# A change to a kernel

A Trainium2 kernel in raw Bass. Each change is traced through the code before it is run; then its result is given, and at the end why.

## The inputs

From the reference program:

~~~python
D_MODEL = 1024
BATCH = 1
SEQ = 1024
DEPTH = 1
D_MIX = D_MODEL
D_CONV = D_MIX // 2
N_CONV_HEADS = 8
CONV_WIDTH = 31
D_POOL = D_MIX - D_CONV
POOL_WINDOWS = (2, 4, 8, 16)
N_POOL_GROUPS = len(POOL_WINDOWS)
POOL_GROUP_DIM = D_POOL // N_POOL_GROUPS
D_IN = 2 * D_CONV + D_POOL
D_FF = 2816
FFN_CONV_WIDTH = 3
EPS = 1e-6
kernel_name = "hybrid_conformer_pool_convffn_block"
_drawn_inputs = setup_inputs
def setup_inputs(seed: int = 0) -> dict:
    key = jax.random.key(seed)
    ks = jax.random.split(key, 17)
    f32 = jnp.float32
    L = DEPTH
    def nrm(k, shape, scale):
        return jax.random.normal(k, shape, f32) * scale
    return {
        "x": jax.random.normal(ks[0], (BATCH, SEQ, D_MODEL), f32),
        "norm_mix_g": 1.0 + nrm(ks[1], (L, D_MODEL), 0.05),
        "w_in": nrm(ks[2], (L, D_MODEL, D_IN), D_MODEL ** -0.5),
        "conv_a_w": nrm(ks[3], (L, CONV_WIDTH, D_CONV), CONV_WIDTH ** -0.5),
        "conv_a_b": nrm(ks[4], (L, D_CONV), 0.02),
        "ln_a_g": 1.0 + nrm(ks[5], (L, D_CONV), 0.05),
        "ln_a_b": nrm(ks[6], (L, D_CONV), 0.02),
        "pool_w": nrm(ks[7], (L, N_POOL_GROUPS, POOL_GROUP_DIM, POOL_GROUP_DIM), POOL_GROUP_DIM ** -0.5),
        "pool_scale": 1.0 + nrm(ks[8], (L, D_POOL), 0.1),
        "w_out": nrm(ks[9], (L, D_MIX, D_MODEL), D_MIX ** -0.5),
        "norm_ffn_g": 1.0 + nrm(ks[10], (L, D_MODEL), 0.05),
        "w_up": nrm(ks[11], (L, D_MODEL, 2 * D_FF), D_MODEL ** -0.5),
        "conv_f_w": nrm(ks[12], (L, FFN_CONV_WIDTH, D_FF), FFN_CONV_WIDTH ** -0.5),
        "conv_f_b": nrm(ks[13], (L, D_FF), 0.02),
        "w_down": nrm(ks[14], (L, D_FF, D_MODEL), D_FF ** -0.5),
        "norm_final_g": 1.0 + nrm(ks[15], (D_MODEL,), 0.05),
    }
def setup_inputs(seed=0):
    import zlib
    import numpy as np
    out = dict(_drawn_inputs(seed))
    spreads = {}
    factors = {'conv_a_b': 3.925, 'ln_a_b': 7.258, 'conv_f_b': 6.64}
    for name, (base, spread) in spreads.items():
        noise = np.random.default_rng([zlib.crc32(name.encode()), seed]).standard_normal(out[name].shape)
        drawn = base * np.exp(spread * noise) if base else spread * noise
        out[name] = __import__('jax').numpy.asarray(drawn.astype(out[name].dtype))
    for name, factor in factors.items():
        out[name] = (out[name] * factor).astype(out[name].dtype)
    return out
~~~

## The kernel

This version passes the check below. Parts that the changes do not touch are left out, as marked.

~~~python
from contextlib import ExitStack
import concourse.bass as bass
from concourse import mybir
P = 128
BANK = 512
F32 = mybir.dt.float32
F32R = mybir.dt.float32r
ALU = mybir.AluOpType
ACT = mybir.ActivationFunctionType
def hybrid_block(nc, x, norm_mix_g, w_in, conv_a_w, conv_a_b, ln_a_g, ln_a_b, pool_w, pool_scale,
                 w_out, norm_ffn_g, w_up, conv_f_w, conv_f_b, w_down, norm_final_g, out):
    _, SEQ, D = x.shape
    DEPTH, TAPS, D_CONV = conv_a_w.shape
    GROUPS, GDIM = pool_w.shape[1:3]
    D_FF = w_down.shape[1]
    FTAPS = conv_f_w.shape[1]
    WINDOWS = (2, 4, 8, 16)
    EPS = 1e-6
    KT = D // P
    TT = SEQ // P
    HALF = SEQ // 2
    HT = TT // 2
# ... lines 23 to 26 left out
    assert DEPTH == 1 and SEQ == D == 2 * BANK and GDIM == P and GROUPS == CT == 4
# ... lines 28 to 112 left out
    def down_slot(m):
        return (m + 3) % 4
# ... lines 115 to 124 left out
    with ExitStack() as ctx:
        def sb(name, shape, dt=F32):
            return ctx.enter_context(nc.sbuf_tensor(name, shape, dt))
        def sem(name):
            return ctx.enter_context(nc.semaphore(name))
        ROWS = TAPS + 4
        BIAS, LN_G, LN_B, SCALE = range(TAPS, ROWS)
# ... lines 132 to 142 left out
        with ExitStack() as mixer:
            def early(name, shape, dt=F32):
                return mixer.enter_context(nc.sbuf_tensor(name, shape, dt))
            w_hi, w_lo = [], []
            for b in range(2):
                w_hi.append(early(f"w_hi{b}", [P, 2 * D], F32R))
                w_lo.append(early(f"w_lo{b}", [P, 2 * D], F32R))
# ... lines 150 to 152 left out
            gain = early("gain", [P, D])
            prod = early("prod", [P, RING, HALF])
            conv = early("conv", [P, 2, CT, HALF])
            w_hi.append(early("w_hi2", [P, 2 * D], F32R))
            w_lo.append(early("w_lo2", [P, 2 * D], F32R))
            tokens = shared("tokens", [P, GROUPS, SEQ], F32)
            w_hi.append(early("w_hi3", [P, 2 * D], F32R))
            w_lo.append(early("w_lo3", [P, 2 * D], F32R))
# ... lines 161 to 169 left out
        with nc.sbuf_tensor("last_hi", [P, SEQ], F32R) as last_hi:
            with nc.sbuf_tensor("unused", [P, SEQ], F32):
                with nc.sbuf_tensor("junk", [P, 2, SEQ], F32) as junk:
                    final_gain = shared("final_gain", [P, D], F32)
# ... lines 174 to 185 left out
        raw = sb("raw", [P, 2, 2 * D])
        x_sb = sb("x_sb", [P, TT, D])
# ... lines 188 to 197 left out
        IN, FFN, FINAL, LN = range(4)
        sumsq = sb("sumsq", [P, 3, TT])
        std = sb("std", [P, 4, TT])
        rstd = sb("rstd", [P, 4, TT])
# ... lines 202 to 215 left out
        def gate_raw(f):
            return raw[:, 1, 0:SEQ] if f == 1 else raw[:, 0, 0:SEQ]
        def value_raw(f):
            return raw[:, 1, SEQ:2 * SEQ] if f == 1 else raw[:, 0, SEQ:2 * SEQ]
        def factor_raw(f, k):
            low, high = slice(0, HALF), slice(HALF, SEQ)
# ... lines 222 to 224 left out
        def down_raw(q):
            return raw[:, 1, q * HALF:(q + 1) * HALF]
# ... lines 227 to 249 left out
        def part_operand(k):
            low, high = slice(0, HALF), slice(HALF, SEQ)
# ... lines 252 to 257 left out
        slot = [ctx.enter_context(nc.psum_tensor(f"slot{s}", [P, 2 * BANK], F32)) for s in range(4)]
        def slot_of(n):
            return slot[SLOT[n]]
# ... lines 261 to 268 left out
        stored = [sem(f"stored{b}") for b in range(4)]
# ... lines 270 to 277 left out
        squares_done = sem("squares_done")
        std_done = sem("std_done")
        rstd_done = sem("rstd_done")
# ... lines 281 to 315 left out
        x2_done = sem("x2_done")
# ... lines 317 to 319 left out
        value1_loaded = [sem(f"value1_loaded{a}") for a in range(2)]
        down_loaded = [sem(f"down_loaded{kk}") for kk in range(2)]
        part_factor = sem("part_factor")
        part_added = sem("part_added")
        a11_hi_done = sem("a11_hi_done")
        a11_ready = sem("a11_ready")
        odd_hi_done = sem("odd_hi_done")
        odd_ready = sem("odd_ready")
        d1_sum = sem("d1_sum")
        d2_sum = sem("d2_sum")
        d12_hi_done = sem("d12_hi_done")
        d12_ready = sem("d12_ready")
        d3_sum = sem("d3_sum")
        d3_hi_done = sem("d3_hi_done")
        d3_ready = sem("d3_ready")
        d4_sum = sem("d4_sum")
        d4_hi_done = sem("d4_hi_done")
        d4_ready = sem("d4_ready")
        final_gain_loaded = sem("final_gain_loaded")
        block_hi = sem("block_hi")
        block_lo = sem("block_lo")
        first_lo = sem("first_lo")
        factor_done = sem("factor_done")
        p1_copied = sem("p1_copied")
        sum_step = sem("sum_step")
        a22_copied = sem("a22_copied")
        a22_hi_done = sem("a22_hi_done")
        a22_ready = sem("a22_ready")
        s1_sum = sem("s1_sum")
        s1_hi_done = sem("s1_hi_done")
        s1_ready = sem("s1_ready")
        s2_sum = sem("s2_sum")
        s2_hi_done = sem("s2_hi_done")
        s2_ready = sem("s2_ready")
        s3_part = sem("s3_part")
        s3_sum = sem("s3_sum")
        s3_hi_done = sem("s3_hi_done")
        s3_ready = sem("s3_ready")
        s4_part = sem("s4_part")
        s4_sum = sem("s4_sum")
        s4_hi_done = sem("s4_hi_done")
# ... lines 361 to 369 stand in the diff
            ("t1", 0, 1), ("t1", 0, 0), ("t1", 1, 1), ("t1", 1, 0), ("t1", 2, 0), ("t1", 3, 0), ("t1", 2, 1),
            ("t1", 3, 1), ("t1", 4), ("t1", 5), ("t1", 6), ("t1", 7), ("diff", 0), ("ya", 0, 0), ("ya", 0, 1),
            ("diff", 1), ("yb", 0), ("ya", 0, 2), ("ya", 0, 3), ("yb", 1), ("diff", 2), ("diff", 3), ("yb", 2),
            ("yb", 3), ("t2", 0), ("t2", 1), ("ya", 1, 0), ("ya", 1, 1), ("ya", 1, 2), ("ya", 1, 3), ("t2", 2),
            ("t2", 3)]
        LO_PIECES = [
            ("t1", 1, 0), ("t1", 0, 0), ("t1", 2, 0), ("t1", 3, 0), ("t1", 0, 1), ("t1", 3, 1), ("t1", 1, 1),
            ("t1", 2, 1), ("t1", 4), ("t1", 5), ("t1", 6), ("t1", 7), ("diff", 0), ("ya", 0, 0), ("ya", 0, 1),
            ("diff", 1), ("yb", 0), ("ya", 0, 2), ("ya", 0, 3), ("yb", 1), ("diff", 2), ("diff", 3), ("yb", 2),
            ("yb", 3), ("t2", 0), ("t2", 1), ("ya", 1, 0), ("ya", 1, 1), ("ya", 1, 2), ("ya", 1, 3), ("t2", 2),
            ("t2", 3)]
        HI_DONE = {piece: n + 1 for n, piece in enumerate(HI_PIECES)}
        LO_DONE = {piece: n + 1 for n, piece in enumerate(LO_PIECES)}
        JOINED = {(0, 0): 1, (0, 1): 1, (1, 0): 2, (1, 1): 2, (2, 0): 3, (2, 1): 3, (3, 0): 4, (3, 1): 4}
        LIGHT = {(0, 0): 5, (0, 1): 20, (1, 0): 11, (2, 0): 11, (1, 1): 12, (3, 0): 10, (2, 1): 14, (3, 1): 14}
        FIRST_TAPS = [(0, 0), (0, 1), (1, 0), (1, 1), (2, 0), (2, 1), (3, 0), (3, 1)]
        PRODUCTS = [
            (0, 0, 2, 3), (0, 0, 1, 2), (0, 0, 3, 5), (0, 1, 1, 4), (0, 1, 5, 6), (0, 1, 9, 10), (0, 1, 7, 8),
            (0, 1, 4, 5), (0, 1, 6, 7), (0, 1, 10, 11), (0, 1, 8, 9), (0, 1, 13, 14), (0, 1, 12, 13),
            (0, 1, 11, 12), (0, 1, 15, 17), (1, 0, 2, 3), (1, 0, 1, 2), (0, 1, 14, 15), (0, 1, 17, 18),
            (1, 0, 3, 5), (1, 0, 7, 8), (1, 0, 5, 7), (0, 1, 18, 20), (1, 0, 8, 10), (1, 1, 2, 3), (1, 1, 1, 2),
            (2, 0, 1, 2), (1, 0, 10, 11), (2, 0, 4, 5), (2, 0, 3, 4), (2, 0, 2, 3), (1, 1, 3, 4), (2, 0, 5, 6),
            (2, 0, 7, 8), (2, 1, 1, 2), (2, 0, 8, 9), (2, 0, 6, 7), (1, 1, 5, 7), (2, 0, 10, 11), (1, 1, 4, 5),
            (2, 0, 9, 10), (3, 0, 2, 3), (3, 0, 1, 2), (3, 0, 3, 5), (1, 1, 7, 8), (3, 1, 1, 2), (3, 0, 7, 8),
            (3, 0, 5, 6), (1, 1, 8, 10), (3, 0, 6, 7), (3, 1, 3, 4), (3, 0, 9, 10), (3, 0, 8, 9), (3, 1, 2, 3),
            (2, 1, 3, 4), (2, 1, 2, 3), (1, 1, 10, 11), (2, 1, 5, 6), (3, 1, 4, 6), (1, 1, 11, 12), (2, 1, 8, 9),
            (3, 1, 6, 7), (2, 1, 4, 5), (3, 1, 7, 8), (2, 1, 9, 10), (2, 1, 6, 8), (2, 1, 10, 11), (3, 1, 8, 9),
            (2, 1, 11, 13), (3, 1, 9, 10), (2, 1, 13, 14), (3, 1, 10, 14)]
        ADDS = [
            (0, 0, 1, 5), (0, 1, 1, 14), (1, 0, 1, 2), (0, 1, 14, 15), (1, 0, 2, 3), (0, 1, 15, 16), (1, 0, 3, 4),
            (0, 1, 16, 17), (1, 0, 4, 5), (0, 1, 17, 18), (1, 0, 5, 6), (0, 1, 18, 19), (1, 0, 6, 8),
            (0, 1, 19, 20), (1, 0, 8, 9), (1, 1, 1, 2), (1, 0, 9, 10), (2, 0, 1, 2), (1, 0, 10, 11), (2, 0, 2, 3),
            (1, 1, 2, 3), (2, 0, 3, 5), (1, 1, 3, 4), (2, 0, 5, 8), (2, 1, 1, 2), (2, 0, 8, 9), (1, 1, 4, 5),
            (2, 0, 9, 10), (1, 1, 5, 7), (2, 0, 10, 11), (3, 0, 1, 5), (1, 1, 7, 8), (3, 0, 5, 7), (3, 1, 1, 2),
            (3, 0, 7, 9), (1, 1, 8, 9), (3, 0, 9, 10), (3, 1, 2, 4), (2, 1, 2, 3), (1, 1, 9, 10), (2, 1, 3, 4),
            (1, 1, 10, 12), (3, 1, 4, 5), (2, 1, 4, 5), (3, 1, 5, 6), (2, 1, 5, 6), (3, 1, 6, 8), (2, 1, 6, 11),
            (3, 1, 8, 9), (2, 1, 11, 12), (3, 1, 9, 12), (2, 1, 12, 14), (3, 1, 12, 14)]
        def counted(table):
            return {step: n + 1 for n, step in enumerate((j, h, s) for j, h, a, e in table for s in range(a, e))}
        first_count = {jh: n + 1 for n, jh in enumerate(FIRST_TAPS)}
        product_count = counted(PRODUCTS)
        add_count = counted(ADDS)
        in_order = [step for step, n in sorted(product_count.items(), key=lambda item: item[1])]
        conv_sum = {jh: slot[CONV_SLOT][:, b * HALF:(b + 1) * HALF]
# ... lines 414 to 431 left out
        def half_of(buf, columns, t):
            if columns:
                return buf.rearrange("p (k n) -> p k n", k=KT)[:, :, t * P:(t + 1) * P]
            return buf[:, t * D:(t + 1) * D]
# ... lines 436 to 443 left out
        def tile_of(m):
            q = m - HT
            return q, slice(m * P, (m + 1) * P), slice(q * P, (q + 1) * P)
        def psum_half(n, b):
            return slot_of(n)[:, b * BANK:(b + 1) * BANK].rearrange("p (k n) -> p k n", k=HT)
        block = ctx.enter_context(nc.Block())
        @block.sync
        def _(sp):
            def load_x(m):
                sp.dma_start(x_sb[:, m, :], x_rows[:, m, :]).then_inc(x_loaded[m], 16)
            def load_gain(src):
                sp.dma_start(gain[:, :], src.broadcast_to([P, D])).then_inc(gain_loaded, 16)
            def load_unit(q):
                if q >= 2 + POOL_UNITS:
                    sp.wait_ge(lo_done, 2 * (q - 2 - POOL_UNITS) + 2)
                elif q >= 2:
                    sp.wait_ge(lo_pool_done, half_count(q - 2, 1))
# ... lines 461 to 464 left out
                sp.dma_start(whole(raw[:, q % 2, :], q < U_OUT), src).then_inc(raw_loaded[q % 2], 16)
            def load_half(q, t):
                at = IN_COLS[q] + t * P
                sp.dma_start(half_of(raw[:, q, :], True, t), w_in_v[:, :, at:at + P]).then_inc(half_loaded[2 * q + t], 16)
            def load_gate(f):
                if f > 1:
                    sp.wait_ge(block_lo, lo_count(BLOCK["up", 0 if f == 2 else f - 1, T4]))
                src = w_up_v[:, :, f * P:(f + 1) * P]
                sp.dma_start(gate_raw(f).rearrange("p (k n) -> p k n", k=KT), src)\
                  .then_inc(gate1_loaded if f == 1 else gate_loaded, 16)
            def load_value(f, a):
                if f > 1:
                    sp.wait_ge(block_lo, lo_count(BLOCK["up", 0 if f == 2 else f - 1, B22 if a else T3]))
                src = w_up_v[:, a * HT:(a + 1) * HT, D_FF + f * P:D_FF + (f + 1) * P]
                sp.dma_start(value_raw(f)[:, a * HALF:(a + 1) * HALF].rearrange("p (k n) -> p k n", k=HT), src)\
# ... lines 480 to 484 left out
            def load_down(i, kk):
# ... lines 486 to 489 left out
                sp.wait_ge(block_lo, lo_count(BLOCK[last_read]))
                sp.dma_start(raw[:, 1, kk * SEQ:(kk + 1) * SEQ], w_down_v[:, 2 * i + kk, :])\
                  .then_inc(down_loaded[kk], 16)
            sp.dma_start(gain_part[:, :], norm_mix_g.rearrange("a (p c) -> (a p) c", p=P)).then_inc(gain_part_loaded, 16)
# ... lines 494 to 503 left out
            def load_rows(dst, at, src):
                rows = src.rearrange("r (c p) -> (r c) p", p=P)
                n = rows.shape[0]
                sp.dma_start(dst[at:at + n, :], rows).then_inc(consts_loaded, 16)
                return at + n
            load_rows(head_rows, load_rows(head_rows, 0, conv_a_w[0]), conv_a_b)
            at = load_rows(rest_rows, load_rows(rest_rows, 0, conv_f_w[0]), conv_f_b)
            for v in (ln_a_g, ln_a_b, pool_scale):
                at = load_rows(rest_rows, at, v)
            sp.dma_start(pw_raw, pool_w_v).then_inc(pool_w_loaded, 16)
            for q in range(2, U_FFN):
                load_unit(q)
            sp.wait_ge(pe_done, J_POOL[-1] + 1)
            load_gain(norm_ffn_g)
            sp.wait_ge(lo_done, 2 * (U_FFN - POOL_UNITS) - 2)
            load_up(0)
            sp.wait_ge(lo_done, 2 * (U_FFN - POOL_UNITS))
            load_gate(1)
            load_value(1, 0)
            load_value(1, 1)
            for j in range(CT):
                for h in range(2):
                    sp.wait_ge(conv_done[h], JOINED[j, h])
                load_x(HT + j)
            load_up(2)
            load_down(0, 0)
            load_down(0, 1)
            for i in range(1, LAST):
                load_up(2 * i + 1)
                load_down(i, 0)
                load_down(i, 1)
                load_up(2 * i + 2)
            load_up(FT - 1)
            load_down(LAST, 0)
            load_down(LAST, 1)
            sp.wait_ge(pe_done, J["up", FT - 1, B22] + 1)
            sp.dma_start(final_gain[:, :], norm_final_g.rearrange("(a d) -> a d", a=1).broadcast_to([P, D]))\
              .then_inc(final_gain_loaded, 16)
            for m in range(TT - 1):
                if m in POOL_TILES:
                    sp.wait_ge(pool_out_ready, POOL_TILES.index(m) + 1)
                else:
                    sp.wait_ge(out_ready, out_count(m))
# ... lines 547 to 553 stand in the diff
                sp.wait_ge(stored[b], 16 * (3 if b == 3 else 2))
        @block.gpsimd
        def _(pool):
            nc.gpsimd.memset(ident[:, :], 0.0).then_inc(ident_ready, 1)
            pool.wait_ge(ident_ready, 1)
            nc.gpsimd.affine_select(out=ident[:, :], in_=ident[:, :], compare_op=ALU.not_equal, fill=1.0,
                                    base=0, pattern=[[-1, P]], channel_multiplier=1).then_inc(ident_ready, 1)
            nc.gpsimd.memset(eps[:, :], EPS).then_inc(small_ready, 1)
            for t in range(WINDOWS[-1]):
                nc.gpsimd.memset(inv_count[:, t:t + 1], 1.0 / (t + 1)).then_inc(small_ready, 1)
            def half_lo(q, t):
                s = W_SLOT[q]
                pool.wait_ge(hi_done, half_count(q, t))
                nc.gpsimd.tensor_tensor(half_of(w_lo[s][:, :], True, t), half_of(raw[:, q % 2, :], True, t),
                                        half_of(w_hi[s][:, :].bitcast(F32), True, t),
                                        ALU.subtract).then_inc(lo_pool_done, 1)
            def window(g, b):
                before = sum(WINDOW_STEPS[k] - (WINDOW_STEPS[k + 1] if k + 1 < GROUPS else 0) for k in range(g + 1, GROUPS))
                if b == 0:
                    pool.wait_ge(tokens_ready, GROUPS - g)
                if g == GROUPS - 1:
                    if b == 0:
                        pool.wait_ge(u_done, CT)
                elif b == (g + 1) % 2:
                    pool.wait_ge(d_step, 3 * (GROUPS - 1 - g))
                w, dst = 2 ** b, tmp[:, b % 2, :]
                src = tmp[:, (b + 1) % 2, :] if b else tokens[:, g, :]
                if before + b:
                    pool.wait_ge(window_step, before + 2 * b)
                nc.gpsimd.tensor_tensor(dst[:, w:SEQ], src[:, w:SEQ], src[:, 0:SEQ - w],
                                        ALU.add).then_inc(window_step, 1)
                nc.gpsimd.tensor_copy(dst[:, 0:w], src[:, 0:w]).then_inc(window_step, 1)
            def add(j, h, s):
                n = product_count[j, h, s]
                if s == 1:
                    pool.wait_ge(first_tap_done, first_count[j, h])
                else:
                    pool.wait_ge(light_step, add_count[j, h, s - 1])
                pool.wait_ge(product_done, n)
                dst = conv[:, h, j, (s if h == 0 else 0):HALF]
                nc.gpsimd.tensor_tensor(dst, dst, prod[:, (n - 1) % RING, (s if h == 0 else 0):HALF],
# ... lines 595 to 801 left out
            for n, m in enumerate(POOL_TILES):
                at = m % 2 * D
                if m >= HT:
                    pool.wait_ge(stored[m % 4], 16)
                pool.wait_ge(scaled, n + 1)
                nc.gpsimd.tensor_tensor(raw[:, m % 4 // 2, at:at + D], x_sb[:, m, :], final_gain[:, :],
                                        ALU.mult).then_inc(pool_out_ready, 1)
        @block.scalar
        def _(act):
            def norm_std(row, m):
# ... lines 812 to 817 left out
                src = slot[down_slot(m)][:, :] if row == FINAL else x_sb[:, m, :]
# ... lines 819 to 821 left out
                nc.scalar.activation(std[:, row, m:m + 1], sumsq[:, row, m:m + 1], ACT.Sqrt,
                                     bias=eps[:, 0:1], scale=1.0 / D).then_inc(std_done, 1)
            def transposed_hi(n, m, rows=slice(0, KT)):
                act.wait_ge(pe_done, n + 1)
                nc.scalar.activation(act_hi[:, rows, m * P:(m + 1) * P],
                                     slot_of(n)[:, :].rearrange("p (k n) -> p k n", k=KT)[:, rows, :],
                                     ACT.Copy).then_inc(act_hi_done, 1)
            def half_hi(q, t):
# ... lines 830 to 841 left out
                nc.scalar.activation(half_of(w_hi[s][:, :], columns, t),
                                     half_of(raw[:, q % 2, :], columns, t), ACT.Copy).then_inc(hi_done, 1)
# ... lines 844 to 847 left out
            def t1_half_hi(m, r):
                transposed_hi(J_T1[m], m, slice(r * HT, (r + 1) * HT))
            def consts_out(b):
                consts = slot_of(J_CONST)
                if b == 0:
                    act.wait_ge(pe_done, J_CONST + 1)
                    nc.scalar.activation(chan_head[:, :], consts[:, 0:HEAD], ACT.Copy).then_inc(chan_ready, 1)
                else:
                    nc.scalar.activation(chan_rest[:, :], consts[:, BANK:BANK + REST_ROWS],
                                         ACT.Copy).then_inc(chan_ready, 1)
# ... lines 858 to 862 left out
            def pool_w_hi():
                act.wait_ge(pool_w_loaded, 16)
                act.wait_ge(normed, TT)
                nc.scalar.activation(pw_hi[:, :, :], pw_raw, ACT.Copy).then_inc(pw_done, 1)
# ... lines 867 to 873 left out
            def pool_tokens(g):
# ... lines 875 to 877 left out
                nc.scalar.activation(tokens[:, g, a:SEQ], slot_of(n)[:, a:SEQ], ACT.Copy).then_inc(tokens_ready, 1)
            def pool_tokens_half():
                n = J_IN[2 * CT + 2]
                act.wait_ge(tokens_half_made, 1)
                nc.scalar.activation(tokens[:, 1, 0:HALF], slot_of(n)[:, 0:HALF], ACT.Copy)\
                  .then_inc(tokens_half_read, 1)
            def first_tap(j, h):
# ... lines 885 to 892 left out
                nc.scalar.activation(conv[:, h, j, :], u[:, j, h * HALF:(h + 1) * HALF], ACT.Identity,
                                     scale=chan_col(j, TAPS - 1), bias=chan_col(j, BIAS))\
                  .then_inc(first_tap_done, 1)
            u_seen = set()
            def product(j, h, s):
# ... lines 898 to 908 left out
                nc.scalar.activation(prod[:, (n - 1) % RING, a - h * HALF:HALF], u[:, j, a - s:(h + 1) * HALF - s],
                                     ACT.Copy, scale=chan_col(j, TAPS - 1 - s)).then_inc(product_done, 1)
# ... lines 911 to 920 left out
            def ln_z(h, i):
                a = h * HT
                act.wait_ge(ln_shift_done, a + i + 1)
                bank = slice((i % 2) * BANK, (i % 2 + 1) * BANK)
                nc.scalar.activation(conv[:, h, i, :], slot_of(J_LN[h][i // 2])[:, bank], ACT.Identity,
                                     bias=shift[:, a + i:a + i + 1],
                                     scale=rstd[:, LN, a + i:a + i + 1]).then_inc(z_done, 1)
            def ln_silu(h, j):
                n = J_BACK[h][j // 2]
                y = slot_of(n)[:, (j % 2) * BANK:(j % 2 + 1) * BANK]
                act.wait_ge(pe_done, n + 1)
                nc.scalar.activation(y, y, ACT.Silu, scale=chan_col(j, LN_G),
                                     bias=chan_col(j, LN_B)).then_inc(silu_done, 1)
                act.wait_ge(silu_done, h * CT + j + 1)
                nc.scalar.activation(act_hi[:, j, h * HALF:(h + 1) * HALF], y,
                                     ACT.Copy).then_inc(act_hi_done, 1)
            def diff_hi(n):
# ... lines 938 to 943 left out
                nc.scalar.activation(act_hi[:, CT + g, :], tokens[:, g, :], ACT.Copy).then_inc(act_hi_done, 1)
            def pool_output(n):
                g = GROUPS - 1 - n
                act.wait_ge(pe_done, J_POOL[n] + 1)
                nc.scalar.activation(act_hi[:, CT + g, :], slot_of(J_POOL[n])[:, :], ACT.Copy,
                                     scale=chan_col(g, SCALE)).then_inc(act_hi_done, 1)
            def block_high(*key):
# ... lines 951 to 978 left out
                nc.scalar.activation(block_at(n, 0), block_raw(n), ACT.Copy).then_inc(block_hi, 1)
            def a22_high(m):
                q, cols, pair = tile_of(m)
                act.wait_ge(pe_done, J_T2[m] + 1)
                nc.scalar.activation(act_lo_f[:, HT:KT, cols], psum_half(J_T2[m], 1), ACT.Copy)\
                  .then_inc(a22_copied, 1)
                nc.scalar.activation(act_hi[:, HT:KT, cols], psum_half(J_T2[m], 1), ACT.Copy)\
                  .then_inc(a22_hi_done, 1)
            def s1_high(m):
                q, cols, pair = tile_of(m)
                act.wait_ge(s1_sum, q + 1)
                nc.scalar.activation(act_hi[:, 0:HT, cols], act_lo_f[:, 0:HT, cols], ACT.Copy).then_inc(s1_hi_done, 1)
            def s2_high(m):
                q, cols, pair = tile_of(m)
                act.wait_ge(s2_sum, q + 1)
                nc.scalar.activation(sums[:, q, S2, 0], sums_f[:, q, S2, 1], ACT.Copy).then_inc(s2_hi_done, 1)
            def s3_high(m):
                q, cols, pair = tile_of(m)
                act.wait_ge(s3_sum, q + 1)
                nc.scalar.activation(sums[:, q, S3, 0], sums_f[:, q, S3, 1], ACT.Copy).then_inc(s3_hi_done, 1)
            def s4_high(m):
                q, cols, pair = tile_of(m)
                act.wait_ge(s4_sum, q + 1)
                nc.scalar.activation(sums[:, q, S4, 0], sums_f[:, q, S4, 1], ACT.Copy).then_inc(s4_hi_done, 1)
# ... lines 1003 to 1007 left out
            def p1_copy(f):
# ... lines 1009 to 1012 left out
                nc.scalar.activation(u2_buf(f), slot[gate_slot(f)][:, 0:BANK], ACT.Copy).then_inc(p1_copied, 1)
            def last_tap(f):
# ... lines 1015 to 1020 left out
                nc.scalar.activation(gv_bufs(f)[2], slot[gate_slot(f)][:, :], ACT.Identity,
                                     scale=fchan_col(f, FTAPS - 1), bias=fchan_col(f, FTAPS))\
# ... lines 1023 to 1026 left out
            def gv_high(f):
# ... lines 1028 to 1030 left out
                nc.scalar.activation(gv_bufs(f)[0], gv_bufs(f)[2], ACT.Copy).then_inc(gv_hi_done, 1)
            def a11_high(i):
# ... lines 1033 to 1035 left out
                nc.scalar.activation(a11_hi[:, :], even_f[:, 0:HALF], ACT.Copy).then_inc(a11_hi_done, 1)
            def d3_high(i):
                act.wait_ge(d3_sum, i + 1)
                nc.scalar.activation(s34_hi[:, 0, :], s34_f[:, 0, :], ACT.Copy).then_inc(d3_hi_done, 1)
            def odd_high(i):
                act.wait_ge(gated, 2 * i + 2)
                nc.scalar.activation(odd_hi[:, :], odd_f[:, :], ACT.Copy).then_inc(odd_hi_done, 1)
            def d12_high(i):
# ... lines 1044 to 1046 left out
                nc.scalar.activation(s12_hi[:, :, :], s12_f[:, :, :], ACT.Copy).then_inc(d12_hi_done, 1)
            def d4_high(i):
                act.wait_ge(d4_sum, i + 1)
                nc.scalar.activation(s34_hi[:, 1, :], s34_f[:, 1, :], ACT.Copy).then_inc(d4_hi_done, 1)
# ... lines 1051 to 1290 left out
                silu(fv - 2)
                p1_copy(fu)
                high_run(i, 6, 7)
                d12_high(i)
                high_run(i, 7, 8)
                odd_high(i)
                high_run(i, 8, 9)
                d4_high(i)
                high_run(i, 9, 13)
                last_tap(fu)
                high_run(i, 13, 15)
                silu(fu)
                high_run(i, 15, 17)
                if i < LAST - 1:
                    a11_high(i + 1)
                    d3_high(i + 1)
                    high_run(i, 17, 18)
                    p1_copy(fv)
                    high_run(i, 18, 21)
                    high_run(i + 1, 0, 2)
                    last_tap(fv)
                    high_run(i + 1, 2, 6)
                else:
                    high_run(i, 17, 18)
                    p1_copy(fv)
                    high_run(i, 18, 21)
                    down_high(LAST, 0)
                    down_high(LAST, 1)
                    last_tap(fv)
                    down_high(LAST, 2)
                    gv_high(fu)
                    down_high(LAST, 3)
                    silu(fv)
                    gv_high(fv)
            nc.scalar.activation(warm_end[:, :], eps[:, :], ACT.Sqrt)
            act.wait_ge(gv_lo_done, len(WHOLE))
            for m in range(TT - 1):
                act.wait_ge(x2_done, m + 1)
                norm_std(FINAL, m)
                if m in POOL_TILES:
                    act.wait_ge(rstd_done, 2 * TT + m + 1)
                    nc.scalar.activation(x_sb[:, m, :], slot[down_slot(m)][:, :], ACT.Copy,
                                         scale=rstd[:, FINAL, m:m + 1]).then_inc(scaled, 1)
            def half_squares(c, total):
                act.wait_ge(x2_done, TT + c)
                act.wait_ge(squares_done, 3 * TT - 1 + c)
                cols = slice(c * BANK, (c + 1) * BANK)
                nc.scalar.activation(junk[:, 1, cols], slot[down_slot(TT - 1)][:, cols], ACT.Square, accum_out=total).then_inc(squares_done, 1)
            first_sum, first_mean = sumsq[:, IN, 0:1], std[:, IN, 0:1]
            half_squares(0, first_sum)
            act.wait_ge(squares_done, 3 * TT)
            nc.scalar.activation(first_mean, first_sum, ACT.Identity, bias=eps[:, 0:1], scale=1.0 / D)\
              .then_inc(half_sum_done, 1)
            half_squares(1, sumsq[:, FINAL, TT - 1:TT])
            act.wait_ge(squares_done, 3 * TT + 1)
# ... lines 1346 to 1351 stand in the diff
                n = row * TT + m + 1
                if row == IN and m >= 2:
                    dve.wait_ge(pe_done, J_T1[m - 2] + 1)
                dve.wait_ge(std_done, n)
                nc.vector.reciprocal(rstd[:, row, m:m + 1], std[:, row, m:m + 1]).then_inc(rstd_done, 1)
                dve.wait_ge(rstd_done, n)
                if row == FINAL:
                    dve.wait_ge(final_gain_loaded, 16)
                elif row == FFN:
                    dve.wait_ge(gain_loaded, 16)
                else:
                    dve.wait_ge(gain_made, 1)
                if row == FINAL:
                    if m >= 4:
                        dve.wait_ge(stored[m % 4], 16)
                    dst, done = raw[:, m % 4 // 2, (m % 2) * D:(m % 2 + 1) * D], out_ready
                else:
                    dst, done = tmp[:, m % 2, :], normed
                g = final_gain if row == FINAL else gain
                src = slot[down_slot(m)][:, :] if row == FINAL else x_sb[:, m, :]
                nc.vector.scalar_tensor_tensor(dst, src, rstd[:, row, m:m + 1], g[:, :],
                                               ALU.mult, ALU.mult).then_inc(done, 1)
            def gain_out():
                dve.wait_ge(pe_done, J_GAIN + 1)
                nc.vector.tensor_copy(gain[:, :].rearrange("p (q c) -> p c q", c=KT),
                                      slot_of(J_GAIN)[:, :].rearrange("p (c q) -> p c q", c=KT)).then_inc(gain_made, 1)
            def transposed_lo(n, m, count, rows=slice(0, KT)):
                dve.wait_ge(act_hi_done, count)
                cols = slice(m * P, (m + 1) * P)
                nc.vector.tensor_tensor(act_lo[:, rows, cols],
                                        slot_of(n)[:, :].rearrange("p (k n) -> p k n", k=KT)[:, rows, :],
                                        act_hi[:, rows, cols].bitcast(F32), ALU.subtract).then_inc(act_lo_done, 1)
            def unit_lo(q, t):
                s, columns = W_SLOT[q], q < U_OUT
                dve.wait_ge(hi_done, 2 * q + t + 1)
                nc.vector.tensor_tensor(half_of(w_lo[s][:, :], columns, t),
                                        half_of(raw[:, q % 2, :], columns, t),
                                        half_of(w_hi[s][:, :].bitcast(F32), columns, t),
                                        ALU.subtract).then_inc(lo_done, 1)
            def t1_lo(m):
                transposed_lo(J_T1[m], m, HI_DONE["t1", m])
            def t1_half_lo(m, r):
                transposed_lo(J_T1[m], m, HI_DONE["t1", m, r], slice(r * HT, (r + 1) * HT))
# ... lines 1395 to 1397 left out
            def tap(j, h):
# ... lines 1399 to 1403 left out
                if s == LIGHT[j, h]:
# ... lines 1405 to 1414 left out
                    op = nc.vector.tensor_scalar(dst, u[:, j, a - s:e - s], tap, None, ALU.mult)
                else:
                    dve.wait_ge(conv_step, last_step[j, h])
                    op = nc.vector.scalar_tensor_tensor(dst, u[:, j, a - s:e - s], tap, dst, ALU.mult, ALU.add)
# ... lines 1419 to 1434 left out
            def make_u(j, half=None):
# ... lines 1436 to 1439 left out
                nc.vector.tensor_tensor(u[:, j, a:e], slot_of(J_IN[2 * j])[:, a:e], tmp[:, j % 2, a:e],
                                        ALU.mult).then_inc(u_half_done if half == 0 else u_done, 1)
            def pool_difference(g):
# ... lines 1443 to 1448 left out
                nc.vector.tensor_tensor(edge[:, 0:w - 1], sums[:, 0:w - 1], inv_count[:, 0:w - 1],
                                        ALU.mult).then_inc(d_step, 1)
                nc.vector.scalar_tensor_tensor(tokens[:, g, w - 1:SEQ], sums[:, w - 1:SEQ], 1.0 / w,
                                               tokens[:, g, w - 1:SEQ], ALU.mult, ALU.subtract)\
# ... lines 1453 to 1456 left out
            def ln_stat(h, i):
                n = J_LN[h][i // 2]
                dve.wait_ge(pe_done, n + 1)
                nc.vector.bn_stats(bn[:, h * HT + i, :], slot_of(n)[:, (i % 2) * BANK:(i % 2 + 1) * BANK])\
# ... lines 1461 to 1466 left out
            def ln_shift(h, b):
                a, n = h * HT + 2 * b, 2 * h + b + 1
                dve.wait_ge(ln_std_done, n)
                nc.vector.reciprocal(rstd[:, LN, a:a + 2], std[:, LN, a:a + 2]).then_inc(ln_rstd_done, 1)
                dve.wait_ge(ln_rstd_done, n)
                for i in range(a, a + 2):
                    nc.vector.tensor_scalar(shift[:, i:i + 1], mean_var[:, i, 0:1], rstd[:, LN, i:i + 1], -1.0,
                                            ALU.mult, ALU.mult).then_inc(ln_shift_done, 1)
            def ya_lo(h, j):
                cols = slice(h * HALF, (h + 1) * HALF)
                dve.wait_ge(act_hi_done, HI_DONE["ya", h, j])
                nc.vector.tensor_tensor(act_lo[:, j, cols],
                                        slot_of(J_BACK[h][j // 2])[:, (j % 2) * BANK:(j % 2 + 1) * BANK],
# ... lines 1480 to 1494 left out
            def yb_lo(n):
                g = GROUPS - 1 - n
                dve.wait_ge(act_hi_done, HI_DONE["yb", n])
                nc.vector.scalar_tensor_tensor(act_lo[:, CT + g, :], slot_of(J_POOL[n])[:, :],
                                               chan_col(g, SCALE), act_hi[:, CT + g, :].bitcast(F32),
                                               ALU.mult, ALU.subtract).then_inc(act_lo_done, 1)
# ... lines 1501 to 1549 left out
            def u2_make(f):
                x6 = slot[value_slot(f)][:, BANK:2 * BANK]
# ... lines 1552 to 1554 left out
            def u3_make(f):
                x7 = slot[gate_slot(f)][:, BANK:2 * BANK]
# ... lines 1557 to 1559 left out
            def value_high_half(f):
                x5, x6 = (slot[value_slot(f)][:, b * BANK:(b + 1) * BANK] for b in range(2))
# ... lines 1562 to 1564 left out
            def gate_high_half(f):
                x7 = slot[gate_slot(f)][:, BANK:2 * BANK]
                dve.wait_ge(pe_done, J["up", f, T4] + 1)
                nc.vector.tensor_tensor(x7, u2_buf(f), x7, ALU.add).then_inc(sum_step, 1)
            def value_low_half(f):
                x5 = slot[value_slot(f)][:, 0:BANK]
                dve.wait_ge(pe_done, J["up", f, B22] + 1)
                nc.vector.tensor_tensor(x5, u2_buf(f), x5, ALU.add).then_inc(sum_step, 1)
            def gate(f):
                t, ps = gv_bufs(f)[2], slot[gate_slot(f)]
                dve.wait_ge(last_tap_done, f + 1)
                for s in (1, 2):
                    if s == 2:
                        dve.wait_ge(gate_one, f + 1)
                    nc.vector.scalar_tensor_tensor(t[:, s:SEQ], ps[:, 0:SEQ - s],
                                                   fchan_col(f, FTAPS - 1 - s), t[:, s:SEQ],
                                                   ALU.mult, ALU.add).then_inc(gate_one if s == 1 else gate_taps, 1)
            def gate_times_value(f):
# ... lines 1583 to 1585 left out
                nc.vector.tensor_tensor(t, t, slot[value_slot(f)][:, :], ALU.mult).then_inc(gated, 1)
# ... lines 1587 to 1633 left out
            def add_down(m):
                dve.wait_ge(pe_done, J["down", LAST, m] + 1)
                dve.wait_ge(part_added, part_count(LAST - 1, 6, 1))
                ps = slot[down_slot(m)][:, :]
                nc.vector.tensor_tensor(ps, x_sb[:, m, :], ps, ALU.add).then_inc(x2_done, 1)
            def add_pair(i, k, p):
# ... lines 1640 to 1648 left out
                dst = x_sb[:, HT * h + 2 * p:HT * h + 2 * p + 2, c * BANK:(c + 1) * BANK]
                nc.vector.tensor_tensor(dst, dst, slot[part_slot(i, p)][:, :].rearrange("p (a n) -> p a n", a=2),
# ... lines 1651 to 1891 left out
                add_pair(i, 0, 0)
                d12_low(i)
                add_pair(i, 0, 1)
                u3_make(fu)
                odd_low(i)
                value_high_half(fu)
                add_part(i, 1)
                gate_high_half(fu)
                d4_low(i)
                add_part(i, 2)
                gate(fu)
                value_low_half(fu)
                add_pair(i, 3, 0)
                gate_times_value(fu)
                add_pair(i, 3, 1)
                add_part(i, 4)
                if i < LAST - 1:
                    d3_make(i + 1)
                    a11_low(i + 1)
                    add_part(i, 5)
                    d3_low(i + 1)
                    add_part(i, 6)
                u2_make(fv)
                u3_make(fv)
                value_high_half(fv)
                gate_high_half(fv)
                gate(fv)
            add_part(LAST - 1, 5)
            gv_low(FT - 2)
            value_low_half(FT - 1)
            gate_times_value(FT - 1)
            add_pair(LAST - 1, 6, 0)
            gv_low(FT - 1)
            add_pair(LAST - 1, 6, 1)
            dve.wait_ge(block_lo, lo_count(len(BLOCKS) - 1))
            def add_half(c):
                dve.wait_ge(pe_done, J["down", LAST, TT - 1, c] + 1)
                dve.wait_ge(part_added, part_count(LAST - 1, 6, 1))
                cols = slice(c * BANK, (c + 1) * BANK)
                ps = slot[down_slot(TT - 1)][:, cols]
                nc.vector.tensor_tensor(ps, x_sb[:, TT - 1, cols], ps, ALU.add).then_inc(x2_done, 1)
# ... lines 1933 to 1949 stand in the diff
                add_down(m)
                if m and m - 1 not in POOL_TILES:
# ... lines 1952 to 1959 stand in the diff
            def slot_read(n):
                if SLOT[n] in last_in:
                    pe.wait_ge(*read[last_in[SLOT[n]]])
                last_in[SLOT[n]] = n
            def three_passes(out_ap, st, mv, first, last, onto=False):
                for s, v in ((0, 0), (0, 1), (1, 0)):
                    mm = nc.tensor.matmul(out_ap, st[s], mv[v], start=first and s == v == 0,
                                          stop=last and s == 1, skip_group_check=onto)
                return mm
            act = (act_hi, act_lo)
            bank = [slice(0, BANK), slice(BANK, 2 * BANK)]
            def constants():
                pe.wait_ge(consts_loaded, 16 * 7)
                slot_read(J_CONST)
                ps = slot_of(J_CONST)
                nc.tensor.transpose(ps[:, 0:HEAD], head_rows[0:HEAD, :], ident[0:HEAD, 0:HEAD])
                mm = nc.tensor.transpose(ps[:, BANK:BANK + REST_ROWS], rest_rows[0:REST_ROWS, :],
                                         ident[0:REST_ROWS, 0:REST_ROWS])
                mm.then_inc(pe_done, 1)
            def gain_rows():
                pe.wait_ge(gain_part_loaded, 16)
                pe.wait_ge(ident_ready, 2)
                slot_read(J_GAIN)
                for c in range(KT):
                    mm = nc.tensor.transpose(slot_of(J_GAIN)[:, c * P:(c + 1) * P],
                                             gain_part[:, c:c + 1].broadcast_to([P, P]), ident[:, :])
                mm.then_inc(pe_done, 1)
            def transpose_tile(n, m, count):
                slot_read(n)
                pe.wait_ge(normed, count)
                for k in range(KT):
                    mm = nc.tensor.transpose(slot_of(n)[:, k * P:(k + 1) * P], tmp[:, m % 2, k * P:(k + 1) * P],
                                             ident[:, :])
                mm.then_inc(pe_done, 1)
            def t1(m):
                pe.wait_ge(ident_ready, 2)
                transpose_tile(J_T1[m], m, m + 1)
            def column_part(ps, s, t, h, rows=range(KT), first=0, last=KT - 1):
                w = [whole(b[s][:, :], True)[:, :, t * P:(t + 1) * P] for b in (w_hi, w_lo)]
                for k in rows:
                    mm = three_passes(ps[:, bank[h]], [b[:, k, :] for b in w],
# ... lines 2001 to 2043 left out
            def ln_tokens(h, b):
# ... lines 2045 to 2047 left out
                for i in range(2):
                    for j in range(CT):
                        cols = slice((2 * b + i) * P, (2 * b + i + 1) * P)
                        mm = nc.tensor.transpose(slot_of(n)[:, i * BANK + j * P:i * BANK + (j + 1) * P],
                                                 conv[:, h, j, cols], ident[:, :])
                mm.then_inc(pe_done, 1)
            def ln_back(h, b):
                n = J_BACK[h][b]
                slot_read(n)
                for i in range(HT):
                    pe.wait_ge(z_done, HT * h + i + 1)
                    for jj in range(2):
                        at = (2 * b + jj) * P
                        mm = nc.tensor.transpose(slot_of(n)[:, jj * BANK + i * P:jj * BANK + (i + 1) * P],
# ... lines 2062 to 2065 left out
            def out(m, r):
# ... lines 2067 to 2071 left out
                cols = slice(m * P, (m + 1) * P)
# ... lines 2073 to 2096 left out
            def product(f, k):
                n = BLOCK["up", f, k]
                out_ap, first = {
                    B11: (slot[gate_slot(f)][:, bank[0]], True),
                    B21: (slot[gate_slot(f)][:, bank[0]], False),
                    T3: (slot[gate_slot(f)][:, bank[1]], True),
                    T4: (slot[gate_slot(f)][:, bank[1]], False),
                    T1: (slot[value_slot(f)][:, bank[0]], True),
                    B22: (slot[value_slot(f)][:, bank[0]], False),
                    T2: (slot[value_slot(f)][:, bank[1]], True)}[k]
# ... lines 2107 to 2151 left out
            def part(i, k):
# ... lines 2153 to 2157 left out
                for p in range(2):
# ... lines 2159 to 2162 left out
                    for b in range(2):
                        cols = slice((2 * p + b) * P, (2 * p + b + 1) * P)
                        mm = three_passes(slot[part_slot(i, p)][:, bank[b]], [hi[:, cols], lo[:, cols]],
                                          [block_at(n, v) for v in range(2)], first, True, not first)
                    mm.then_inc(pe_done, 1)
            def slot_free(m):
                return (scaled, POOL_TILES.index(m) + 1) if m in POOL_TILES else (out_ready, out_count(m))
            def down_row(m, kk):
# ... lines 2171 to 2178 left out
                cols = slice(m * P, (m + 1) * P)
                hi, lo, t = gv_bufs(2 * LAST + kk)
                for h in range(2):
# ... lines 2182 to 2184 left out
                    mm = three_passes(slot[down_slot(m)][:, bank[h]], [hi[:, cols], lo[:, cols]],
# ... lines 2186 to 2188 left out
            def last_down_tile():
                m = TT - 1
                pe.wait_ge(*slot_free(m - HT))
                cols = slice(m * P, (m + 1) * P)
                for h in range(2):
                    for kk in range(2):
                        hi, lo, t = gv_bufs(2 * LAST + kk)
                        n = BLOCK["down", LAST, 2 * kk + h]
                        mm = three_passes(slot[down_slot(m)][:, bank[h]], [hi[:, cols], lo[:, cols]],
# ... lines 2198 to 2202 left out
            def idle_turns(s, b, count):
                for n in range(count):
                    at = b * BANK + n % HT * P
                    nc.tensor.transpose(slot[s][:, at:at + P], ident[:, :], ident[:, :])
# ... lines 2207 to 2365 left out
~~~

## The check

Each version is built for the chip and then run in the instruction-level simulator with its race detector on. The run must end, and the outputs must be finite and agree with the reference within bounds. A version can fail by a data race, a semaphore race, a deadlock, NaN or inf, wrong values, a read of memory that it has not written, or a refusal by the build. The simulator fills memory that was never written with NaN and refuses most reads of bytes that still belong to an earlier tile.

## Change 1, to the kernel above

~~~diff
--- before.py
+++ after.py
@@ -361,9 +361,11 @@
         s4_ready = sem("s4_ready")
         out_ready = sem("out_ready")
         half_sum_done = sem("half_sum_done")
+        half_gained = sem("half_gained")
+        half_scaled = sem("half_scaled")
         pool_out_ready = sem("pool_out_ready")
         scaled = sem("scaled")
-        POOL_TILES = (2, TT - 3)
+        POOL_TILES = (2, HT)
         def out_count(m):
             return sum(k not in POOL_TILES for k in range(m + 1))
         HI_PIECES = [
@@ -547,7 +549,10 @@
                 sp.dma_start(out_rows[:, m, :], raw[:, m % 4 // 2, (m % 2) * D:(m % 2 + 1) * D])\
                   .then_inc(stored[m % 4], 16)
             for c in range(2):
-                sp.wait_ge(out_ready, out_count(TT - 2) + 1 + c)
+                if c == 0:
+                    sp.wait_ge(half_scaled, 1)
+                else:
+                    sp.wait_ge(out_ready, out_count(TT - 2) + 1)
                 sp.dma_start(out_rows[:, TT - 1, c * BANK:(c + 1) * BANK],
                              raw[:, 1, D + c * BANK:D + (c + 1) * BANK]).then_inc(stored[3], 16)
             for b in range(4):
@@ -1346,6 +1351,10 @@
             act.wait_ge(half_sum_done, 1)
             nc.scalar.activation(std[:, FINAL, TT - 1:TT], sumsq[:, FINAL, TT - 1:TT], ACT.Sqrt,
                                  bias=first_mean, scale=1.0 / D).then_inc(std_done, 1)
+            act.wait_ge(half_gained, 1)
+            act.wait_ge(rstd_done, 3 * TT)
+            nc.scalar.activation(raw[:, 1, D:D + BANK], raw[:, 1, D:D + BANK], ACT.Copy,
+                                 scale=rstd[:, FINAL, TT - 1:TT]).then_inc(half_scaled, 1)
         @block.vector
         def _(dve):
             def norm_apply(row, m):
@@ -1933,17 +1942,19 @@
             def final_scale(m):
                 dve.wait_ge(std_done, 2 * TT + m + 1)
                 nc.vector.reciprocal(rstd[:, FINAL, m:m + 1], std[:, FINAL, m:m + 1]).then_inc(rstd_done, 1)
-            def apply_halves():
+            def gain_first_half():
+                dve.wait_ge(x2_done, TT)
+                dve.wait_ge(stored[3], 16)
+                nc.vector.tensor_tensor(raw[:, 1, D:D + BANK], slot[down_slot(TT - 1)][:, 0:BANK], final_gain[:, 0:BANK],
+                                        ALU.mult).then_inc(half_gained, 1)
+            def apply_second_half():
                 m = TT - 1
                 dve.wait_ge(std_done, 3 * TT)
                 nc.vector.reciprocal(rstd[:, FINAL, m:m + 1], std[:, FINAL, m:m + 1]).then_inc(rstd_done, 1)
                 dve.wait_ge(rstd_done, 3 * TT)
-                dve.wait_ge(stored[3], 16)
-                for c in range(2):
-                    cols = slice(c * BANK, (c + 1) * BANK)
-                    nc.vector.scalar_tensor_tensor(raw[:, 1, D + c * BANK:D + (c + 1) * BANK], slot[down_slot(m)][:, cols],
-                                                   rstd[:, FINAL, m:m + 1], final_gain[:, cols],
-                                                   ALU.mult, ALU.mult).then_inc(out_ready, 1)
+                nc.vector.scalar_tensor_tensor(raw[:, 1, D + BANK:2 * D], slot[down_slot(m)][:, BANK:D],
+                                               rstd[:, FINAL, m:m + 1], final_gain[:, BANK:D],
+                                               ALU.mult, ALU.mult).then_inc(out_ready, 1)
             for m in range(TT - 1):
                 if m - 1 in POOL_TILES:
                     final_scale(m - 1)
@@ -1952,8 +1963,9 @@
                     norm_apply(FINAL, m - 1)
             add_half(0)
             add_half(1)
+            gain_first_half()
             norm_apply(FINAL, TT - 2)
-            apply_halves()
+            apply_second_half()
         @block.tensor
         def _(pe):
             last_in = {}
~~~

### Trace

1. Hunks in diff order.
   - Semaphores `half_gained` and `half_scaled` are added. `POOL_TILES` goes from (2, 5) to (2, 4), which moves `out_count`, `slot_free`, the sync store waits, the gpsimd loop, the scalar loop and the vector loop.
   - Sync: the store of tile 7, half 0, waits `half_scaled` 1. Half 1 waits `out_ready` at `out_count(6) + 1`.
   - Scalar: after the last Sqrt, an in-place Copy with scale on `raw[:, 1, D:D+BANK]`.
   - Vector: `apply_halves` is split into `gain_first_half` (slot 2 bank 0 times `final_gain`, into raw) and `apply_second_half`.
   - Vector: call order is now add_half(0), add_half(1), gain_first_half, norm_apply(FINAL, 6), apply_second_half.

2. Counts. With (2, 4), `out_count` is 1, 2, 2, 3, 3, 4, 5 for m = 0..6. The vector loop runs as follows:
   - m=0 add_down(0); m=1 add_down(1), norm_apply 0; m=2 add_down(2), norm_apply 1.
   - m=3 final_scale(2), add_down(3); m=4 add_down(4), norm_apply 3.
   - m=5 final_scale(4), add_down(5); m=6 add_down(6), norm_apply 5.
   - After the loop, norm_apply 6 and then the second half.

   `out_ready` is incremented by tiles 0, 1, 3, 5, 6 and then the second half, for values 1 to 6. Sync waits 1, 2, 3, 4, 5 for those tiles and 6 for the half. Each value names its own producer.

3. `rstd_done`. The FINAL row adds one per tile in order 0..7, so tile m brings 17 + m. Scalar waits `2 * TT + m + 1`, which is 19 for tile 2 and 21 for tile 4. Those come from final_scale(2) and final_scale(4). The last is 24 = `3 * TT`, from apply_second_half, and both waits on it match.

4. Can tile 4 on the pool path deadlock? add_down(4) brings `x2_done` to 5. Scalar runs norm_std(FINAL, 4), bringing `std_done` to 21. Vector reaches final_scale(4) after norm_apply 3, which waits `std_done` 20, given by scalar's tile 3. Scalar then passes `rstd_done` 21 and increments `scaled` to 2. Gpsimd waits `stored[0]` 16, which is the store of tile 0, needing only `out_ready` 1. No cycle appears.

5. Buffers of tile 4. Scalar overwrites `x_sb[:, 4, :]`. Its last reader was add_down(4), and `act.wait_ge(x2_done, m + 1)` covers it. Gpsimd writes `raw[:, 0, 0:D]`, since 4 % 4 // 2 = 0 and at = 0. The sync store reads the same place. The earlier content was tile 0's output, finished at `stored[0]` 16, and the second `stored[0]` increment follows `pool_out_ready` 2. `final_gain` reaches gpsimd through norm_apply 0's wait on `final_gain_loaded`, then final_scale and `scaled`.

6. Slot reuse. `down_slot` gives tile 4 slot 3, 5 slot 0, 6 slot 1, 7 slot 2. The predecessors are tiles 0, 1, 2, 3, with slot_free values out_ready 1, out_ready 2, scaled 1, out_ready 3. These equal the earlier ones, as the tables agree up to tile 3. The printed wait for tile 7 is `pe.wait_ge(*slot_free(m - HT))`. Tile 4's slot 3 is now read by scalar's scaling Copy, later than its norm. No printed tensor instruction targets slot 3 afterwards. Calls to `idle_turns` are left out and stay unjudged.

7. Tile 5 is back on vector. `dve.wait_ge(stored[m % 4], 16)` waits `stored[1]`, the store of tile 1, before `raw[:, 0, D:2D]` is written. The second store on `stored[1]` needs `out_ready` 4, so it cannot feed that wait.

8. gain_first_half. It waits `x2_done` 8, which is add_half(0) after seven add_downs. The read of bank 0 of slot 2 is therefore ordered behind its write on the same engine. `stored[3]` 16 is tile 3's store, so `raw[:, 1, D:2D]` is free. The next `stored[3]` increment needs `half_scaled`, and later needs `out_ready` 6, both after this wait. Operands are one PSUM input and one SBUF input with an fp32 SBUF output, all starting at partition 0, which is legal.

9. Does another engine touch bank 0 of slot 2 meanwhile? Scalar's half_squares(0) reads `slot[down_slot(TT - 1)][:, cols]` with cols 0:512 after `x2_done` 8 and `squares_done` 23. gain_first_half waits `x2_done` 8 and `stored[3]` 16, and neither follows that read, so no semaphore orders the two reads. Formerly `std_done` 24 stood between them. The Trainium skill's PSUM page says a ScalarE read with a VectorE read on one bank and quadrant collides on silicon. This is a true hazard of the chip. As a memory race, though, both accesses only read, so neither can change the other's bytes in an ordering sense.

10. Would they overlap in time? Vector first performs add_half(1), which waits for the tensor engine's second half: two kk times three passes of 512 columns. half_squares(0) can start as soon as add_half(0) ends, and covers only 512 elements. It is normally finished before add_half(1) ends, unless scalar is late with tile 6's norm. Then scalar has half_squares(1), on bank 1, beside vector on bank 0: different banks. An overlap is possible but not the usual schedule.

11. In-place scaling. Scalar waits `half_gained` 1, so the gained values have landed, then `rstd_done` 24 for the scalar operand. It reads and writes the same elements one to one. Sync stores after `half_scaled` 1. Vector's second half writes `raw[:, 1, D+BANK:2D]`, disjoint, with tile 3's store already waited for in gain_first_half. Its PSUM bank 1 read follows `std_done` 24, hence half_squares(1) is over.

12. Deadlock at the tail. Vector's norm_apply 6 waits `std_done` 23, given by scalar before half_squares. apply_second_half waits 24, given before scalar waits for `half_gained`. Scalar then needs `half_gained` (already issued by vector) and `rstd_done` 24. All of it advances. Final waits: `stored[3]` gets tile 3 and two halves, 48 = 16 * 3; the others get 32.

13. Values. (x2 * gain) * rstd equals (x2 * rstd) * gain apart from rounding. Both halves of tile 7 are stored once. Two more semaphores are small growth; the total cannot be formed from the printed lines.

14. Weighing. Counts, buffers and waits close. The riskiest new access is gain_first_half's read of slot 2 bank 0 beside scalar's read of it: its data is closed by `dve.wait_ge(x2_done, TT)`, while the bank collision is avoided only by timing. The forecast is a pass, with a PSUM bank conflict reported as the main alternative.

Verdict before the run: it passes the check (chance of passing: 71 in 100).

### Result

The version failed with a data race.

~~~text
PsumBankConflict: PSUM bank conflict (core 0): DVE READ(slot2) and the earlier Activation READ(slot2) both use PSUM bank 4, partitions 0-31, and nothing orders them: the earlier instruction is Activation instruction #604 and engine DVE is only synchronized with Activation instructions through #601.
Prior Instruction I-3037 : ACT Activation wait:S[squares_done]>=23 out=[dt.float32@junk_set+1024:[[2048, 128], [1, 512]], dt.float32@sumsq_set:[[24, 128], [1, 1]]] in=[dt.float32@slot2_set:[[1024, 128], [1, 512]], 0, 1, 0] func=ActivationFunctionType.Square  update:S[squares_done]++1
Current Instruction I-4926 : DVE TensorTensor wait:S[stored3]>=16 out=[dt.float32@raw_set+3072:[[4096, 128], [1, 512]]] in=[dt.float32@slot2_set:[[1024, 128], [1, 512]], dt.float32@final_gain_set:[[1024, 128], [1, 512]]] op=AluOpType.mult  update:S[half_gained]++1
~~~

## Trying a fix

Step 9 found it: DVE I-4926 is `gain_first_half`, Activation I-3037 is `half_squares(0)`, both reading bank 4, slot2's first. `x2_done` 8 admits both. DVE must wait for I-3037's own increment, which takes `squares_done` from 23 to 24, `3 * TT`.

~~~diff
--- before.py
+++ after.py
@@ -1945,4 +1945,5 @@
             def gain_first_half():
                 dve.wait_ge(x2_done, TT)
+                dve.wait_ge(squares_done, 3 * TT)
                 dve.wait_ge(stored[3], 16)
                 nc.vector.tensor_tensor(raw[:, 1, D:D + BANK], slot[down_slot(TT - 1)][:, 0:BANK], final_gain[:, 0:BANK],
~~~

The vector read of bank 4 now follows the scalar read. The later increment of `squares_done` to 25 comes from `half_squares(1)`, which itself waits for 24, so it is ordered behind the counted ones. That call uses the other bank. No cycle appears: `half_squares(0)` needs `x2_done` 8, given before this wait. The risk left is a second fault behind the first, in tile 4's later read of slot 3 or the in-place scaling. Chance of passing: 90 in 100.

The patched version passed the check.

The run confirms the cure: both reads stay in place and now have an order. It tested change 1 and the added wait together, and the patched version was not run on a chip. "DVE must wait" is too narrow: an edge from vector's read to the first Square would also do, by a wait on `half_gained` in `half_squares(0)`. Given up is the freedom of vector's read to precede that Square.

## Why change 1 failed

The rule is on the Trainium skill's PSUM page: two different engines on one bank and quadrant need an order, reads included. In the passing kernel, `dve.wait_ge(std_done, 3 * TT)` stood before vector's read, and that count comes from a Sqrt after both squares.

On a chip, the skill page says overlapping reads raise `PSUM_COLLISION` and mostly return wrong data. Whether the two reads of the failing version overlap there is not run, but nothing in it prevents it.

The trace in hindsight. Step 9 found the exact pair and wrote that "no semaphore orders the two reads". It then discounted this with "both accesses only read, so neither can change the other's bytes". That assumed the checker cares about bytes only, although the page cited counts reads against reads.

Step 10 weighed durations: "normally finished before add_half(1) ends". That assumed a timing where an order was needed. `add_half(1)` waits `pe_done` and `part_added` and nothing of scalar's, so it gives no edge to the Square.

Step 14 repeats the second error: "the bank collision is avoided only by timing" is the failure itself, yet the forecast was a pass. The waits in `half_squares` and `gain_first_half`, set side by side, showed it before the run. The patched version adds one wait between them and leaves the rest of the change in place.

The counts in steps 2, 3, 6 and 8 hold.

To carry over. When a PSUM read moves ahead of the wait that followed another engine's read of the same bank, look for a chain of waits from one of the two reads to the other, direct or through other engines; a shared producer or a likely timing gives none, and two reads of one bank and quadrant still conflict.
